# A change to a kernel

A Trainium2 kernel in Tile. Each change is traced through the code before it is run; then its result is given, and at the end why.

## The inputs

From the reference program:

~~~python
D_MODEL = 2048
BATCH = 1
SEQ = 512
DEPTH = 1
HEAD_DIM = 128
D_MIX = D_MODEL
FOX_HEADS = 8
NSA_HEADS = 8
NSA_KV_HEADS = 2
NSA_GROUP = NSA_HEADS // NSA_KV_HEADS
CMP_LEN = 32
CMP_STRIDE = 16
CMP_HIDDEN = 2 * HEAD_DIM
SLC_LEN = 64
SLC_TOPK = 16
WINDOW = 512
Q_BLOCK = 128
D_FF = ((8 * D_MODEL // 3 + 255) // 256) * 256
ROPE_THETA = 10000.0
NORM_EPS = 1e-6
MASK_VALUE = -1e30
SEL_BONUS = 1e6
D_IN = (3 * FOX_HEADS * HEAD_DIM + FOX_HEADS + NSA_HEADS * HEAD_DIM
        + 6 * NSA_KV_HEADS * HEAD_DIM + 3 * NSA_HEADS)
kernel_name = "hymba_fox_nsa_adaln_block"
_drawn_inputs = setup_inputs
def setup_inputs(seed: int = 0) -> dict:
    key = jax.random.key(seed)
    ks = jax.random.split(key, 24)
    f32 = jnp.float32
    nrm = lambda k, shape, s: jax.random.normal(k, shape, f32) * s
    L = DEPTH
    x = jax.random.normal(ks[0], (BATCH, SEQ, D_MODEL), f32)
    c = jax.random.normal(ks[1], (BATCH, D_MODEL), f32)
    offset = jax.random.randint(ks[2], (BATCH, 1), 0, 1024, dtype=jnp.int32)
    positions = offset + jnp.arange(SEQ, dtype=jnp.int32)[None, :]
    return {
        "x": x,
        "c": c,
        "positions": positions,
        "w_ada": nrm(ks[3], (L, D_MODEL, 6 * D_MODEL), 0.5 * D_MODEL ** -0.5),
        "b_ada": nrm(ks[4], (L, 6 * D_MODEL), 0.02),
        "norm_attn": 1.0 + nrm(ks[5], (L, D_MODEL), 0.02),
        "norm_ffn": 1.0 + nrm(ks[6], (L, D_MODEL), 0.02),
        "w_in": nrm(ks[7], (L, D_MODEL, D_IN), D_MODEL ** -0.5),
        "b_fgate": 2.0 + nrm(ks[8], (L, FOX_HEADS), 0.5),
        "cmp_pos": nrm(ks[9], (L, CMP_LEN, HEAD_DIM), 0.02),
        "w_kc1": nrm(ks[10], (L, CMP_LEN * HEAD_DIM, CMP_HIDDEN), (CMP_LEN * HEAD_DIM) ** -0.5),
        "w_kc2": nrm(ks[11], (L, CMP_HIDDEN, HEAD_DIM), CMP_HIDDEN ** -0.5),
        "w_vc1": nrm(ks[12], (L, CMP_LEN * HEAD_DIM, CMP_HIDDEN), (CMP_LEN * HEAD_DIM) ** -0.5),
        "w_vc2": nrm(ks[13], (L, CMP_HIDDEN, HEAD_DIM), CMP_HIDDEN ** -0.5),
        "beta_fox": 1.0 + nrm(ks[14], (L, FOX_HEADS * HEAD_DIM), 0.02),
        "beta_nsa": 1.0 + nrm(ks[15], (L, NSA_HEADS * HEAD_DIM), 0.02),
        "w_out": nrm(ks[16], (L, D_MIX, D_MODEL), D_MIX ** -0.5),
        "w_gate": nrm(ks[17], (L, D_MODEL, D_FF), D_MODEL ** -0.5),
        "w_up": nrm(ks[18], (L, D_MODEL, D_FF), D_MODEL ** -0.5),
        "w_down": nrm(ks[19], (L, D_FF, D_MODEL), D_FF ** -0.5),
        "final_norm": 1.0 + nrm(ks[20], (D_MODEL,), 0.02),
    }
def setup_inputs(seed=0):
    import zlib
    import numpy as np
    out = dict(_drawn_inputs(seed))
    spreads = {}
    factors = {'norm_attn': 8.0,
     'norm_ffn': 8.0,
     'cmp_pos': 8.0,
     'beta_fox': 8.0,
     'beta_nsa': 8.0,
     'final_norm': 2.878}
    for name, (base, spread) in spreads.items():
        noise = np.random.default_rng([zlib.crc32(name.encode()), seed]).standard_normal(out[name].shape)
        drawn = base * np.exp(spread * noise) if base else spread * noise
        out[name] = __import__('jax').numpy.asarray(drawn.astype(out[name].dtype))
    for name, factor in factors.items():
        out[name] = (out[name] * factor).astype(out[name].dtype)
    return out
~~~

## The kernel

This version passes the check below. Parts that the changes do not touch are left out, as marked.

~~~python
from contextlib import ExitStack
import numpy as np
import concourse.bass as bass
import concourse.tile as tile
from concourse import mybir
from concourse._compat import with_exitstack
F32 = mybir.dt.float32
F32R = mybir.dt.float32r
I32 = mybir.dt.int32
AF = mybir.ActivationFunctionType
OP = mybir.AluOpType
AX = mybir.AxisListType
P = 128
T = 512
NT = T // P
D = 2048
ND = D // P
DFF = 5632
HD = 128
FH = 8
# ... lines 21 to 27 left out
R_C, R_D, R_F, R_V = 1.0, 1.0, 1.0, 0.6
SCALE = HD ** -0.5
NCMP = 31
C_QF, C_KF, C_VF, C_FL = 0, 1024, 2048, 3072
# ... lines 32 to 60 left out
    for _ in range(3):
# ... lines 62 to 68 left out
def hymba_block(ctx: ExitStack, tc: tile.TileContext, x, c, positions, w_ada, b_ada, norm_attn,
# ... lines 70 to 73 left out
    w_ada, w_in, w_out = w_ada[0], w_in[0], w_out[0]
    w_gate, w_up, w_down = w_gate[0], w_up[0], w_down[0]
    w_kc1, w_kc2, w_vc1, w_vc2 = w_kc1[0], w_kc2[0], w_vc1[0], w_vc2[0]
    def pool(stack, name, bufs=1, **kw):
        return stack.enter_context(tc.tile_pool(name=name, bufs=bufs, **kw))
    con = pool(ctx, "con")
    aw = ExitStack()
    act = pool(aw, "act")
    wts = pool(aw, "wts")
    pk = ExitStack()
# ... lines 84 to 86 left out
    def uid(s):
        n_uid[0] += 1
        return f"{s}_{n_uid[0]}"
    SETS = {"mm": 4, "s": 3, "o": 1}
    BANKS_A = ["mm"] * 4
    BANKS_B = ["s", "s", "s", "o"]
    ctx.enter_context(tc.manual_schedule(engines={mybir.EngineType.SP}))
    def bank(tag, shape=(P, T)):
        return ps.tile(list(shape), F32, tag=tag, name=uid("ps" + tag), bufs=SETS[tag])
    def split_ap(t):
        return t.bitcast(F32)
# ... lines 98 to 101 left out
    md = ExitStack()
    mid = pool(md, "mid")
    st = ExitStack()
    early = pool(st, "early")
    st.enter_context(tc.manual_schedule())
    crow = early.tile([ND, P], F32, name="crow")
# ... lines 108 to 125 left out
    bfg = con.tile([P, FH], F32, name="bfg")
    nc.gpsimd.dma_start(bfg, b_fgate.to_broadcast([P, FH]))
    sl = con.tile([P, ND], F32, name="sl")
    se = con.tile([P, ND], F32, name="se")
    b = bank("o")
    nc.tensor.transpose(b[:, 0:ND], crow, ident[0:ND, 0:ND])
    crow = b[:, 0:ND]
    nc.scalar.activation(se, crow, AF.Exp, scale=-1.0)
# ... lines 134 to 148 left out
    def rows_of(r, tag, s):
        b = bank(tag)
        for t in range(NT):
            nc.tensor.matmul(b[:, t * P:(t + 1) * P], r[:, t:t + 1].to_broadcast([P, P]), ident,
                             start=True, stop=True)
        nc.scalar.copy(s, b)
        return s
    ssq = con.tile([P, NT], F32, name="ssq")
    ssq4 = early.tile([P, NT, 4], F32, name="ssq4")
    xT = early.tile([P, ND, T], F32, name="xT")
    tags = BANKS_A + BANKS_B
    for t in range(NT):
        for g in range(4):
            src = xtok[t, g // 2][:, g % 2, :]
            b = bank(tags[(t * 4 + g) % 8], (P, 4, P))
# ... lines 164 to 176 left out
    b = bank("s")
    nc.tensor.transpose(b[:, 0:P], rows1, ident)
    nc.vector.tensor_copy(vec[:, 0:P], b[:, 0:P])
    b = bank("s")
# ... lines 181 to 184 left out
    beta = vec[:, 128:144]
    fin = vec[:, 144:160]
    posT = vec[:, 160:192]
    rstd1 = rows_of(rstd_of(ssq, D, "rs1"), "mm", early.tile([P, T], F32, name="rstd1"))
    mod = con.tile([P, 96], F32, name="mod")
    spare, n_split = [], [0]
    def load_w(parts, ct, nk=2, extra=None, src=None, width=T, bufs=3):
        return fetch_w(parts, ct, nk, extra, src, width, bufs)()
    def fetch_w(parts, ct, nk=2, extra=None, src=None, width=T, bufs=3):
# ... lines 194 to 196 left out
        for part, n in parts:
            nc.sync.dma_start(wr[:, :, w:w + n], part(ct * nk * P, nk))
            w += n
        held = []
        def high():
            n_split[0] += 1
            if spare and n_split[0] % 3 == 0:
                both = spare[0].tile([P, 2, nk, width], F32R, tag="wx", name=uid("wx"), bufs=1)
# ... lines 205 to 209 left out
            if extra is not None:
                e = extra[:, ct * nk:(ct + 1) * nk, :]
                todo.append((slice(w, w + e.shape[2]), e))
            held.extend((wh, wl, todo))
# ... lines 214 to 217 left out
        def low(sc, v):
            nc.vector.tensor_tensor(held[1][:, :, sc], v, split_ap(held[0])[:, :, sc], op=OP.subtract)
# ... lines 220 to 227 left out
        def high_now():
            early_high.append(1)
# ... lines 230 to 232 left out
    def cols(wd, c0, n):
        def f(r0, nk):
            return wd[r0:r0 + nk * P, c0:c0 + n].rearrange("(k p) n -> p k n", p=P)
        return (f, n)
    def cols2(wd, c0, step, cnt, n):
        return [cols(wd, c0 + i * step, n) for i in range(cnt)]
    def mm_ws(dst, wh, wl, k, w0, ah, al, first, last):
        w = slice(w0, w0 + P)
        nc.tensor.matmul(dst, wh[:, k, w], ah, start=first, stop=False)
        nc.tensor.matmul(dst, wh[:, k, w], al, start=False, stop=False)
        nc.tensor.matmul(dst, wl[:, k, w], ah, start=False, stop=last)
    def mm_as(dst, wh, wl, ah, al, first, last, **kw):
        nc.tensor.matmul(dst, ah, wh, start=first, stop=False, **kw)
        nc.tensor.matmul(dst, al, wh, start=False, stop=False, **kw)
        nc.tensor.matmul(dst, ah, wl, start=False, stop=last, **kw)
    def gemm(parts, a, nchunk, outs, extra=None, order=None, n_ada=0, n_cmp=0, n_att=0, k0=0, k1=None,
             hook=None, start=0, first=()):
        order = list(range(nchunk)) if order is None else order
# ... lines 251 to 257 stand in the diff
                for k in range(2):
                    i = ct * 2 + k
                    piece(wh, wl, k, a[order[i]], i == start, i == nchunk - 1)
                if 2 * n + 2 in (len(pieces) - len(pieces) % 2, 2 * len(pieces)):
                    att.run(n_att)
            if hook is not None:
                hook(ct)
    def ahead(parts, ct=0, extra=None):
        w = load_w(parts, ct, extra=extra)
        return [lambda: w]
    def bank_pieces(out):
        kind, w0, n, b = out
        def ws(wh, wl, k, ahl, first, last):
            mm_ws(b, wh, wl, k, w0, *ahl, first, last)
        def tok(t):
            ts = slice(t * P, (t + 1) * P)
            def f(wh, wl, k, ahl, first, last):
                ah, al = ahl[0][:, ts], ahl[1][:, ts]
                if kind == "as":
                    mm_as(b[t][:, 0:n], wh[:, k, w0:w0 + n], wl[:, k, w0:w0 + n], ah, al, first, last)
                else:
                    pick = [v[:, k, 0:3 * P].rearrange("p (a b) -> p a b", b=P)[:, 0::2, :]
                            if kind == "as02" else v[:, k, w0:w0 + n] for v in (wh, wl)]
                    mm_as(b[t // 2][:, t % 2, :], pick[0], pick[1], ah, al,
                          first and t % 2 == 0, last, skip_group_check=True)
            return f
        return [ws] if kind == "ws" else [tok(t) for t in range(NT)]
    class Attention:
        def __init__(self):
            self.queue, self.wait, self.pv, self.credit = [], [], None, 0.0
        def step(self):
            if self.pv is not None:
# ... lines 290 to 295 left out
            if self.queue:
                it = self.queue.pop(0)
                it[0]()
                self.wait.append(it)
# ... lines 300 to 311 left out
    side_ada, side_cmp = [], []
    def pump(side, n):
        while n and side:
            try:
                next(side[0])
                n -= 1
            except StopIteration:
                side.pop(0)
    def ada_block(pl, sec, j, width=512, nj=2):
        acc = pl.tile([P, width], F32, tag="acc", name=uid("acc"), bufs=1)
        c0 = sec * D + j * width
        src = w_ada[:, c0:c0 + width].rearrange("(q p) n -> p q n", p=P)
        n = width // P
        for q0 in range(0, ND, nj):
            wr = wts.tile([P, nj, width], F32, tag="wr", name=uid("ad"), bufs=3)
            nc.sync.dma_start(wr, src[:, q0:q0 + nj, :])
            for q in range(nj):
                s = sl[:, q0 + q:q0 + q + 1]
                if q0 + q == 0:
                    nc.vector.tensor_scalar(acc, wr[:, q, :], s, None, op0=OP.mult)
                else:
                    nc.vector.scalar_tensor_tensor(acc, wr[:, q, :], s, acc, op0=OP.mult, op1=OP.add)
            yield
        b = bank("s")
        for i in range(n):
            nc.tensor.matmul(b[:, i:i + 1], acc[:, i * P:(i + 1) * P], one_col, start=True, stop=True,
                             skip_group_check=True)
        m0 = sec * ND + j * n
        nc.vector.tensor_tensor(mod[:, m0:m0 + n], b[:, 0:n], b_mod[:, m0:m0 + n], op=OP.add)
    a_vec = con.tile([P, 2, ND], F32, name="a_vec")
    def scale_vec(which, i0, n):
        s0 = (1 if which == 0 else 4) * ND + i0
        nv = n_attn if which == 0 else n_ffn
        nc.vector.scalar_tensor_tensor(a_vec[:, which, i0:i0 + n], mod[:, s0:s0 + n], 1.0,
                                       nv[:, i0:i0 + n], op0=OP.add, op1=OP.mult)
    def act_tile(name, i):
        h = act.tile([P, T], F32R, tag="ah", name=uid(name + "h"), bufs=ND)
        l = act.tile([P, T], F32R, tag="al", name=uid(name + "l"), bufs=ND)
        return h, l
    def modulate(which, i, src, rb, pl):
        return modulate_b(*modulate_a(which, i, src, rb, pl))
    def modulate_a(which, i, src, rb, pl):
        sh = mod[:, (0 if which == 0 else 3) * ND + i:(0 if which == 0 else 3) * ND + i + 1]
        t = pl.tile([P, T], F32, tag="mt", name=uid("mt"), bufs=2)
        nc.vector.scalar_tensor_tensor(t, src, a_vec[:, which, i:i + 1], rb, op0=OP.mult, op1=OP.mult)
        h, l = act_tile("u", i)
        nc.scalar.activation(h, t, AF.Identity, bias=sh)
        return h, l, t, sh
    def modulate_b(h, l, t, sh):
        nc.vector.scalar_tensor_tensor(l, t, sh, split_ap(h), op0=OP.add, op1=OP.subtract)
        return h, l
    cosT = sinT = None
    def tables():
        nonlocal cosT, sinT
        cosT = mid.tile([P, T], F32, tag="cos", name="cosT")
        sinT = mid.tile([P, T], F32, tag="sin", name="sinT")
# ... lines 368 to 371 left out
        for dst, turn in ((sinT, 0.0), (cosT, 0.25)):
            kk = mid.tile([P, T], F32, tag="wx", name=uid("kk"))
# ... lines 374 to 377 left out
            nc.vector.tensor_scalar(kk, kk, MAGIC, None, op0=OP.subtract)
# ... lines 379 to 391 left out
    S0 = [bank(t) for t in BANKS_B]
    S1 = [bank("mm") for _ in range(3)]
    p_qn = [cols(w_in, C_QN, 512)]
    p_cmp = [cols(w_in, C_KC, 512)]
    p_s1 = [cols(w_in, C_KS, 256), cols(w_in, C_KW, 128)]
    part = None
    u = []
    NJ = ND // 2
    HJ = NJ // 2
# ... lines 401 to 406 left out
    def unit(w, k, i, n, m, outs):
        return lambda: bank_pieces(("ws", m * P, P, outs[m]))[0](w[0], w[1], k, u[i], i == 0, i == n - 1)
    def units(w, pr, outs, n):
        return [unit(w, k, 2 * pr + k, n, m, outs) for k in range(2) for m in range(len(outs))]
    def keep_half():
        nonlocal part
        part = mid.tile([P, 4, T], F32, tag="wx", name="part")
# ... lines 414 to 418 left out
        S0[:] = [bank(t) for t in BANKS_B]
    xsp = dram.tile([ND, P, T], F32, name="xsp")
# ... lines 421 to 428 left out
    tiles, accs, rows, sums, halves, fetched, todo = {}, {}, {}, {}, {}, {}, []
# ... lines 430 to 432 left out
    while step < SLOTS + 8 or todo:
        j, r = divmod(step, 8)
        if j < NJ:
            tiles[step] = early.tile([P, 2, T], F32, tag="adw", name=uid("ad"), bufs=ADW)
            for i, sec in ((0, 1), (1, 0)):
                c0 = sec * D + j * 256
# ... lines 439 to 445 left out
        if 1 < j <= NJ and i < len(fetched[j - 1]):
            w = fetched[j - 1][i]()
            halves.setdefault(j - 1, []).append(w)
            pr = 2 * (j - 1 - HJ) + i // 2
# ... lines 450 to 464 left out
        if 0 <= n < SLOTS and on_pe(n):
            jj, q = n // 8, 2 * (n % 8) + 1
            first = n == 0 or not on_pe(n - 1)
            if first:
                rows[jj] = bank("mm")
            nc.tensor.matmul(rows[jj], sl[:, q:q + 1].to_broadcast([P, P]), tiles[n][:, 1, :],
                             start=first, stop=not on_pe(n + 1))
# ... lines 472 to 476 left out
        if n is not None:
            jj = n // 8
            sums[jj] = bank("mm")
            for av, one in ((rows.pop(jj), one_col[0:1, :]), (accs.pop(jj), one_col)):
                for i in range(4):
                    nc.tensor.matmul(sums[jj][:, i:i + 1], av[:, i * P:(i + 1) * P], one,
                                     start=one is not one_col and i == 0, stop=one is one_col,
                                     skip_group_check=True)
        n = due(step, 1)
        if n is not None:
            jj = n // 8
            for k2, sec in ((0, 1), (1, 0)):
                m0 = sec * ND + 2 * jj
# ... lines 490 to 496 left out
        if n is not None:
            u.extend([modulate_b(*h) for h in pend])
            jj = n // 8
            if jj == 0:
                halves[0].append(fetched[0][1]())
            if jj < HJ:
                todo += units(halves[jj][0], jj, S0, ND // 2) + units(halves[jj][1], jj, S1, ND)
            if jj == HJ - 1:
                todo.append(keep_half)
        n = due(step, 3 if step < SLOTS else 2)
        if n is not None and n // 8 >= HJ:
            todo += units(halves[n // 8][1], n // 8, S1, ND)
        for _ in range(3 if step >= 8 * HJ + LAGS[3] else 1 + (len(todo) > KEEP)):
# ... lines 510 to 514 left out
        if step == SLOTS + 6:
            z_first = [fetch_w(p_qn, HJ + i) for i in range(3)]
            w = z_first[0]()
            z_first[0] = lambda w=w: w
    for i in range(ND):
        nc.sync.dma_start(xsp[i], xT[:, i, :])
    st.close()
    at = ExitStack()
    pa = pool(at, "pa")
    pb = pool(at, "pb")
    ca = pa.tile([P, K_ALL - K_CM], F32, name="ca")
    cmask, cneg = ca[:, 0:P], ca[:, P:]
    def sc_tile(name):
        return pa.tile([P, T], F32, tag="sc", name=uid(name), bufs=5)
    def pair(tag, bufs, name, shape=(P, T)):
        return (pa.tile(list(shape), F32R, tag=tag + "h", name=uid(name + "h"), bufs=bufs),
                pa.tile(list(shape), F32R, tag=tag + "l", name=uid(name + "l"), bufs=bufs))
    def roped(src, dst, scale, ct, snt, n):
        sw = sc_tile("sw")[:, 0:n]
        r = sc_tile("r")[:, 0:n]
        nc.scalar.activation(sw[0:64], src[64:128], AF.Copy, scale=scale)
        nc.scalar.activation(sw[64:128], src[0:64], AF.Copy, scale=scale)
        nc.vector.scalar_tensor_tensor(r, src, scale, ct, op0=OP.mult, op1=OP.mult)
# ... lines 538 to 541 left out
        nc.vector.tensor_tensor(l, r, split_ap(h), op=OP.subtract)
    def evac_pair(src, dst, scale=None):
        h, l = dst
        if scale is None:
            nc.scalar.copy(h, src)
            nc.vector.tensor_tensor(l, src, split_ap(h), op=OP.subtract)
        else:
            nc.scalar.activation(h, src, AF.Copy, scale=scale)
            nc.vector.scalar_tensor_tensor(l, src, scale, split_ap(h), op0=OP.mult, op1=OP.subtract)
# ... lines 551 to 558 left out
    def v_banks():
        return [bank("mm", (P, 2, 256)) for _ in range(2)]
    def v_evac(bks):
        vt = v_tiles()
        for i in range(2):
            evac_pair(bks[i], (vt[0][:, 2 * i:2 * i + 2, :], vt[1][:, 2 * i:2 * i + 2, :]))
        return vt
    def q_tmp(name):
        return pa.tile([P, T], F32, tag="qh", name=uid(name), bufs=6)
    kch = pa.tile([P, 2, 32], F32R, name="kch")
    kcl = pa.tile([P, 2, 32], F32R, name="kcl")
    vch = pa.tile([P, 2, P], F32R, name="vch")
    vcl = pa.tile([P, 2, P], F32R, name="vcl")
    def compress(which, w1, w2d):
        hb = bank("s", (P, 256))
        for s in range(2):
            if s == 0:
                both = mid.tile([P, 2, 16, 64], F32R, tag="wx", name=uid("cA"))
# ... lines 577 to 580 left out
            for g in range(2):
                raw = q_tmp("cr").rearrange("p (l b) -> p l b", b=32)
# ... lines 583 to 587 left out
            for l0 in range(16 * s, 16 * s + 16, 2):
                wr = sc_tile("w1")
                nc.sync.dma_start(wr.rearrange("p (l n) -> p l n", n=256),
                                  w1[l0 * P:(l0 + 2) * P, :].rearrange("(l p) n -> p l n", p=P))
                w = pair("k", 6, "w1")
# ... lines 593 to 601 left out
        ht = pa.tile([P, 2, 2, 32], F32, name=f"ht{which}")
        nc.vector.memset(ht, 0.0)
        g1 = q_tmp("g1")[0:63, 0:256]
        g2 = q_tmp("g2")[0:63, 0:256]
        nc.scalar.copy(g1, hb[0:63])
        nc.vector.tensor_tensor(g2, g1, g1, op=OP.mult)
        nc.vector.tensor_scalar(g2, g2, 0.044715 * GC, GC, op0=OP.mult, op1=OP.add)
        nc.vector.tensor_tensor(g2, g2, g1, op=OP.mult)
        nc.scalar.activation(g2, g2, AF.Tanh)
        nc.vector.tensor_scalar(g2, g2, 1.0, 0.5, op0=OP.add, op1=OP.mult)
        nc.vector.tensor_tensor(g2, g1, g2, op=OP.mult)
        yield
        b = bank("s", (P, 2, 64))
# ... lines 615 to 618 left out
        if which == 0:
            b = bank("s", (P, 2, 32))
            for m in range(2):
                nc.tensor.matmul(b, w2[:, m, :], ht[:, m], start=m == 0, stop=m == 1)
            sw = q_tmp("kcsw")[:, 0:64].rearrange("p (g b) -> p g b", b=32)
            kr = pa.tile([P, 2, 32], F32, name="kcr")
# ... lines 625 to 632 left out
            nc.vector.tensor_tensor(kcl, kr, split_ap(kch), op=OP.subtract)
        else:
            for g in range(2):
                b = bank("s", (P, P))
                for m in range(2):
                    hr = pa.tile([P, 4, 32], F32, tag="hr", name=uid("hr"), bufs=1)
                    nc.vector.tensor_copy(hr, ht[:, m, g:g + 1, :].to_broadcast([P, 4, 32]))
                    nc.tensor.matmul(b, hr.rearrange("p a b -> p (a b)"), w2[:, m, :],
                                     start=m == 0, stop=m == 1)
                evac_pair(b, (vch[:, g, :], vcl[:, g, :]))
        yield
    def z_qn(g, nxt, **kw):
        Z = [bank("mm") for _ in range(4)]
        gemm([cols(w_in, C_QN + 512 * g, 512)], u, ND, [("ws", i * P, P, Z[i]) for i in range(4)], **kw)
        w = nxt()
# ... lines 648 to 667 stand in the diff
    nc.sync.dma_start(tri, cst[:, K_TRI:K_TRI + T])
    zsm = pa.tile([P, NT, 32], F32, name="zsm")
    vn = {0: v_tiles()}
    for t in range(NT):
        nc.scalar.copy(zsm[:, t, :], bks[t][:, 256:288])
        evac_pair(bks[t][:, 0:256], (vn[0][0][:, t, :], vn[0][1][:, t, :]))
    lf = pa.tile([P, NT, 8], F32, name="lf")
    la = pa.tile([P, NT, 8], F32, name="la")
    lb = pa.tile([P, NT, 8], F32, name="lb")
    nc.vector.tensor_tensor(lf, zsm[:, :, 0:8], bfg[:, None, :].to_broadcast([P, NT, 8]), op=OP.add)
    nc.scalar.activation(la, lf, AF.Abs)
    nc.scalar.activation(la, la, AF.Exp, scale=-1.0)
    nc.scalar.activation(la, la, AF.Ln, bias=1.0)
    nc.vector.tensor_scalar(lb, lf, 0.0, None, op0=OP.min)
    nc.vector.tensor_tensor(lf, lb, la, op=OP.subtract)
    gate = pa.tile([P, NT, 24], F32, name="gate")
    nc.scalar.activation(gate, zsm[:, :, 8:32], AF.Exp, scale=-1.0)
    nc.vector.tensor_scalar(gate, gate, 1.0, None, op0=OP.add)
    nc.vector.reciprocal(gate, gate)
    b = bank("s")
    for t in range(NT):
        nc.tensor.matmul(b[0:8, t * P:], lf[:, t, :], tri[:, 0:T - t * P],
                         start=t == 0, stop=t == NT - 1)
    cumd = dram.tile([8, 4, T], F32, name="cumd")
    cum = [pa.tile([8, T], F32R, tag="sc", name=f"cum{i}", bufs=5) for i in range(4)]
    nc.scalar.copy(cum[0], b[0:8, :])
    nc.vector.tensor_tensor(cum[1], b[0:8, :], split_ap(cum[0]), op=OP.subtract)
    for i in range(2):
        nc.vector.tensor_scalar(cum[2 + i], split_ap(cum[i]), -1.0, None, op0=OP.mult)
    for i in range(4):
        nc.gpsimd.dma_start(cumd[:, i, :], split_ap(cum[i]))
# ... lines 699 to 705 stand in the diff
        box = {}
        def score(t):
            def f():
                n = (t + 1) * P
                qs = slice(t * P, n)
                s = bank("s")[:, 0:n]
                nc.tensor.matmul(s, qp[0][:, qs], kp[0][:, 0:n], start=True, stop=False)
                nc.tensor.matmul(s, qp[0][:, qs], kp[1][:, 0:n], start=False, stop=False)
                nc.tensor.matmul(s, qp[1][:, qs], kp[0][:, 0:n], start=False, stop=bias is None)
                if bias is not None:
                    L, R, r0 = bias
                    nc.tensor.matmul(s, L[r0:r0 + 4, qs], R[r0:r0 + 4, 0:n], start=False, stop=True)
                nc.vector.tensor_tensor(s[:, qs], s[:, qs], cs[:, K_NEG:K_NEG + P], op=OP.add)
                mx = pa.tile([P, 1], F32, tag="mx", name=uid("mx"), bufs=4)
                ls = pa.tile([P, 1], F32, tag="ls", name=uid("ls"), bufs=4)
# ... lines 721 to 724 left out
                if gcol is not None:
# ... lines 726 to 729 left out
        def flip(t):
            def f():
# ... lines 732 to 734 left out
                tb = bank("s", (P, NT, P))
# ... lines 736 to 739 left out
        def pv():
            if first:
                obank["o"] = bank("o")
                if pre is not None:
                    pre(obank["o"])
            n = 3 * NT
            for i, (vi, pi, k) in enumerate([(vi, 0, k) for k in range(NT) for vi in range(2)]
                                            + [(0, 1, k) for k in range(NT)]):
                nc.tensor.matmul(obank["o"][:, k * P:], vp[vi][:, k, v0:v0 + P],
                                 box["hl"[pi]][:, 4 * k:3 * k + NT, :], start=first and pre is None and i == 0,
                                 stop=pv_done is not None and i == n - 1)
            if pv_done is not None:
                pv_done(obank["o"])
        return [(score(t), flip(t), pv if t == NT - 1 else None) for t in range(NT)]
    def head_out(grp, h):
        def f(ob):
# ... lines 756 to 758 left out
            if h == 0:
                osum[grp] = [pa.tile([P, T], F32, tag="osum", name=f"osum{grp}")]
                nc.scalar.activation(osum[grp][0], ob, AF.Square)
# ... lines 762 to 764 left out
            if grp == 0 and h == FH - 1:
                osum[grp].append(sq)
            else:
                nc.gpsimd.tensor_tensor(osum[grp][0], osum[grp][0], sq, op=OP.add)
        return f
    def sum_rstd(tiles, n, tag, name, b=None):
        b = bank(tag) if b is None else b
        for i, a in enumerate(tiles):
            for t in range(NT):
                nc.tensor.matmul(b[:, t:t + 1], a[:, t * P:(t + 1) * P], one_col, start=i == 0 and t == 0,
                                 stop=i == len(tiles) - 1, skip_group_check=True)
        return rstd_of(b[:, 0:NT], n, name)
    def nsa_items(g):
        box = {}
        def score(t):
            def f():
                qs = slice(t * P, (t + 1) * P)
                sb = bank("s", (P, 4, 32))
# ... lines 783 to 791 left out
                m4 = pa.tile([P, 4], F32, tag="m4", name=uid("m4"), bufs=2)
                nc.vector.tensor_reduce(m4, p, axis=AX.X, op=OP.max)
                nc.vector.tensor_tensor(p, p, m4.unsqueeze(2).to_broadcast([P, 4, 32]), op=OP.subtract)
# ... lines 795 to 803 left out
        def flip(t):
            def f():
# ... lines 806 to 808 left out
                tb = bank("s", (P, P))
# ... lines 810 to 828 left out
    bks = v_banks()
    bkk = bank("mm")
    gemm(p_v1, u, ND, [("ws", P, P, bkk), ("as02", 0, 2 * P, bks)], n_ada=1, n_att=R_C, first=w_v1)
    w_q1 = ahead([cols(w_in, C_QN + 512, 512)])
    kn["w", 1] = pair("k", 6, "kn")
    roped(bkk, kn["w", 1], 1.0, cosT, sinT, T)
    vn[1] = v_evac(bks)
    p_qk = [[cols(w_in, c + 256 * pr, 256) for c in (C_QF, C_KF)] for pr in range(4)]
    w_qk = z_qn(1, lambda: ahead(p_qk[0]), n_ada=1, n_att=R_D, first=w_q1)
# ... lines 838 to 841 left out
    def mix_chunk(src, i, rb):
        (nc.gpsimd if i >= FH or i % 2 else nc.vector).tensor_tensor(src, src, rb, op=OP.mult)
        h, l = act_tile("y", i)
        nc.scalar.activation(h, src, AF.Copy, scale=beta[:, i:i + 1])
        nc.vector.scalar_tensor_tensor(l, src, beta[:, i:i + 1], split_ap(h), op0=OP.mult, op1=OP.subtract)
        y[i] = (h, l)
    def reload(i):
        o = sc_tile("or")
        nc.sync.dma_start(o, osp[i])
        return o
    def mix_nsa():
        while "r" not in rs_n:
            yield
        rb = rows_of(rs_n["r"], "s", q_tmp("rbn"))
        yield
        for h in range(NH):
            mix_chunk(reload(8 + h), 8 + h, rb)
            yield
# ... lines 860 to 869 stand in the diff
        for i in range(2):
            q = pair("q", 6, "qf")
            evac_pair(Z[i], q, SCALE)
            k = pair("k", 6, "kf")
            evac_pair(Z[2 + i], k)
            qk.append((q, k))
        bks = v_banks()
        gemm(p_vf, u, ND, [("as2", 0, 256, bks)], n_ada=1, n_att=R_V,
             hook=mix_hook if pr == 3 else None, first=w_vf)
        if pr < 3:
            w_qk = ahead(p_qk[pr + 1])
        vf = v_evac(bks)
        if pr % 2 == 0:
            L = mid.tile([P, T], F32R, tag="cos", name=uid("L"))
            R = mid.tile([P, T], F32R, tag="sin", name=uid("R"))
            nc.vector.memset(split_ap(L), 1.0)
            nc.vector.memset(split_ap(R), 1.0)
            for i in range(4):
                h = 2 * pr + i
                nc.gpsimd.dma_start(split_ap(L)[32 * i:32 * i + 2, :], cumd[h, 0:2, :])
                nc.gpsimd.dma_start(split_ap(R)[32 * i + 2:32 * i + 4, :], cumd[h, 2:4, :])
        if pr == 0:
            att.queue.append((lambda: None,
                              lambda: rs_n.update(r=sum_rstd(osum[1], NH * HD, "s", "rsn")), None))
        for i in range(2):
            h = 2 * pr + i
            att.queue += branch_items(qk[i][0], qk[i][1], vf, i * P, None, (L, R, 32 * (h % 4)),
# ... lines 897 to 918 stand in the diff
    fs = ExitStack()
    ring1 = pool(fs, "ring1", side="right", reuse_waits="tile")
    rs = ExitStack()
    res = pool(rs, "res", side="right", reuse_waits="tile")
    wo = ExitStack()
    pf = sqp = pool(wo, "pf")
    hT = [res.tile([P, T], F32, name=f"hT{i}") for i in range(ND)]
    hsd = [dram.tile([P, T], F32, name=f"hsd{i}") for i in range(ND)]
    def add_sq(src, i, acc, name):
        if i == 0:
            acc["t"] = sqp.tile([P, T], F32, tag="osum", name=name)
            nc.scalar.activation(acc["t"], src, AF.Square)
# ... lines 931 to 935 left out
        else:
            sum_tok(acc, sq, False, i == ND - 1)
    def sum_tok(acc, a, first, last):
        for t in range(NT):
            nc.tensor.matmul(acc["b"][:, t:t + 1], a[:, t * P:(t + 1) * P], one_col, start=first and t == 0,
                             stop=last, skip_group_check=True)
    def res_add(i0, Z, sec, acc, name):
        for m in range(len(Z)):
            i = i0 + m
            nc.vector.scalar_tensor_tensor(hT[i], Z[m], mod[:, sec * ND + i:sec * ND + i + 1], hT[i],
                                           op0=OP.mult, op1=OP.add)
            if acc is not None:
                add_sq(hT[i], i, acc, name)
    KG, NG, HT = ND // 2, DFF // 256, T // 2
# ... lines 950 to 954 left out
    def w_load(s):
        g, k = divmod(s, KG)
        c = slice(g * HT, (g + 1) * HT)
        raw[s] = ring1.tile([P, 4, HT], F32, tag="raw", name=uid("raw"), bufs=6)
        nc.sync.dma_start(raw[s][:, 0:2, :], wu_v[:, :, k, c])
        nc.sync.dma_start(raw[s][:, 2:4, :], wg_v[:, :, k, c])
    def w_sums(s):
        f, t = raw[s], ring1.tile([P, 4, HT], F32, tag="sum", name=uid("sum"), bufs=2)
        nc.vector.tensor_tensor(t[:, 0:2, :], f[:, 1:3, :], f[:, 0:1, :].to_broadcast([P, 2, HT]), op=OP.add)
        nc.vector.tensor_tensor(t[:, 2, :], t[:, 0, :], f[:, 2, :], op=OP.add)
        nc.vector.tensor_tensor(t[:, 3, :], t[:, 2, :], f[:, 3, :], op=OP.add)
        sums[s] = t
    def x_high(s):
        hx[s] = ring1.tile([P, 3, HT], F32R, tag="hx", name=uid("hx"), bufs=3)
        nc.scalar.copy(hx[s], raw[s][:, 1:4, :])
    def x_low(s):
        lx[s] = ring1.tile([P, 3, HT], F32R, tag="lx", name=uid("lx"), bufs=4)
        nc.scalar.activation(lx[s], raw[s][:, 1:4, :], AF.Copy, scale=-1.0)
        nc.gpsimd.dma_start(split_ap(lx[s]), raw[s][:, 1:4, :], accum_op=OP.add)
# ... lines 974 to 976 left out
    def s_split(s):
# ... lines 978 to 980 left out
        nc.vector.tensor_tensor(ls[s], sums[s], split_ap(hs[s]), op=OP.subtract)
    V, tmix, ur = {}, {}, {}
    def u_raw(k):
        ur[k] = []
        for i in (k, k + KG):
            dst = hT[i] if k < 5 else ev.tile([P, T], F32, tag="ev", name=uid("ur"), bufs=6)
            nc.vector.scalar_tensor_tensor(dst, hT[i], a_vec[:, 1, i:i + 1], rb, op0=OP.mult, op1=OP.mult)
            ur[k].append(dst.rearrange("p (a b) -> p a b", b=HT))
    def u_mix(k, eng):
        a, b = ur[k]
        t = ring2.tile([P, 4, HT], F32, tag="tmix", name=uid("tmix"), bufs=2)
        eng.tensor_tensor(t[:, 0, :], a[:, 1, :], a[:, 0, :], op=OP.subtract)
        eng.tensor_tensor(t[:, 3, :], b[:, 1, :], t[:, 0, :], op=OP.subtract)
        eng.tensor_tensor(t[:, 2, :], b[:, 1, :], a[:, 1, :], op=OP.subtract)
        eng.tensor_tensor(t[:, 1, :], t[:, 3, :], b[:, 0, :], op=OP.subtract)
        tmix[k] = t
    def u_split(k):
# ... lines 998 to 1001 left out
        sa, sb = (mod[:, 3 * ND + i:3 * ND + i + 1] for i in (k, k + KG))
        for lo, n, v, sh in ((0, 1, a[:, 0:1, :], sa), (1, 2, b, sb), (3, 2, t[:, 0:2, :], None),
                            (5, 1, t[:, 2:3, :], dsh[:, k:k + 1]), (6, 1, t[:, 3:4, :], sb)):
            d = slice(lo, lo + n)
            if sh is None:
                nc.scalar.copy(h[:, d, :], v)
                nc.vector.tensor_tensor(l[:, d, :], v, split_ap(h)[:, d, :], op=OP.subtract)
            else:
                nc.scalar.activation(h[:, d, :], v, AF.Identity, bias=sh)
                nc.vector.scalar_tensor_tensor(l[:, d, :], v, sh, split_ap(h)[:, d, :], op0=OP.add, op1=OP.subtract)
# ... lines 1012 to 1034 left out
    def evac(g):
        g2, g1, u1, u2 = (ev_tile() for _ in range(4))
        tt = nc.vector.tensor_tensor
        nc.scalar.copy(g2, B["P1"])
        tt(g1, g2, B["P2"], op=OP.add)
        tt(g2, g2, B["P6"], op=OP.subtract)
        tt(u1, g2, B["P7"], op=OP.add)
        tt(g2, g2, B["P5"], op=OP.subtract)
        tt(u2, B["P5"], u1, op=OP.subtract)
        tt(g2, g2, B["P3"], op=OP.add)
        tt(u1, u1, B["P4"], op=OP.add)
        return g, g1, g2, u1, u2
    def glu(g, g1, g2, u1, u2):
        nc.scalar.activation(g1, g1, AF.Silu)
        nc.scalar.activation(g2, g2, AF.Silu)
        nc.vector.scalar_tensor_tensor(u1, u1, -1.0, g1, op0=OP.mult, op1=OP.mult)
        nc.vector.tensor_tensor(u2, u2, g2, op=OP.mult)
# ... lines 1052 to 1086 stand in the diff
    nc.vector.tensor_tensor(dsh, mod[:, 3 * ND + KG:4 * ND], mod[:, 3 * ND:3 * ND + KG], op=OP.subtract)
    r2 = rstd_of(hsum["b"][:, 0:NT], D, "rs2")
# ... lines 1089 to 1096 stand in the diff
    ev = pool(es, "ev", reuse_waits="tile")
    ring2 = pool(us, "ring2", reuse_waits="tile")
    upool = [pool(us, "u0", reuse_waits="tile")]
    ada5, acc5 = {}, {}
    def ada_load(n):
        j, q = divmod(n, 4)
        ada5[n] = ring2.tile([P, 4, HT], F32, tag="tmix", name=uid("ad"), bufs=2)
        c = slice(5 * D + j * HT, 5 * D + (j + 1) * HT)
        nc.sync.dma_start(ada5[n], w_ada[q * T:(q + 1) * T, c].rearrange("(q p) n -> p q n", p=P))
    def ada_add(n, i):
        j, q = n // 4, 4 * (n % 4) + i
        w, s1 = ada5[n][:, i, :], sl[:, q:q + 1]
        if q == 0:
# ... lines 1110 to 1113 left out
    def ada_sum(j):
# ... lines 1115 to 1119 left out
        m0 = 5 * ND + 2 * j
        nc.vector.tensor_tensor(mod[:, m0:m0 + 2], b[:, 0:2], b_mod[:, m0:m0 + 2], op=OP.add)
    rb = ps2.tile([P, T], F32, tag="y", name=uid("py"), bufs=8)
    for t in range(NT):
        nc.tensor.matmul(rb[:, t * P:(t + 1) * P], r2[:, t:t + 1].to_broadcast([P, P]), ident, start=True, stop=True)
    w_sums(3)
# ... lines 1126 to 1133 left out
    for s in range(S):
        g, k = divmod(s, KG)
        if s + 6 < S:
            w_load(s + 6)
        if s + 3 < KG:
            u_raw(s + 3)
            if s + 3 == KG - 1:
                rs.close()
                upool.append(pool(us1, "u1", side="right", reuse_waits="tile"))
# ... lines 1143 to 1148 left out
        if 4 <= s + 3 < S:
            x_low(s + 3)
        if 3 <= s + 2 < S:
            x_high(s + 2)
            if s + 2 > 3:
                w_sums(s + 2)
# ... lines 1155 to 1162 left out
        if k == KG - 1 and s < S - 1:
# ... lines 1164 to 1167 left out
            late.append(lambda e=e: glu(*e))
# ... lines 1169 to 1171 left out
    ft = ExitStack()
    hT = []
# ... lines 1174 to 1176 left out
    hT += [hp.tile([P, T], F32, name=f"hU{i}") for i in range(5)]
    wts = region("wts2")
    pf = region("pf2")
    f_pool = {("h", 0): region("fh0")}
    sqp = region("hp1")
    hT += [sqp.tile([P, T], F32, name=f"hU{i}") for i in range(5, ND)]
# ... lines 1183 to 1190 left out
    def banks4():
        which[0] ^= 1
        return [bank(t) for t in (BANKS_B if which[0] else BANKS_A)]
    def h_tile(i):
        r = pf.tile([P, T], F32, tag="hr", name=uid("hr"), bufs=8)
# ... lines 1196 to 1202 left out
        nc.vector.tensor_tensor(l, r, split_ap(h), op=OP.subtract)
        return h, l
    w_first = [fetch_w([cols(w_down, 0, 512)], 0)]
# ... lines 1206 to 1211 left out
    ms.close()
    kk.close()
    pk = ExitStack()
    ps = pool(pk, "ps3", space=bass.MemoryType.PSUM, reuse_waits="tile")
    a += [h_tile(i) for i in range(6, 12)]
    for p, ph in enumerate(phases):
# ... lines 1218 to 1220 left out
        for g in range(4):
            Z = banks4()
            def hook(ct):
                if p == 0 and ct == 2:
                    for i in range(4 * g, 4 * g + 4):
                        nc.sync.dma_start(hT[i], hsd[i])
                if p == 3 and g == 3 and ct == 2:
                    fsum["b"] = bank("o")
                    sum_tok(fsum, fsum["t"], True, False)
                if nxt and (ct % 2 or nk < 12):
                    b.append(h_tile(nxt.pop(0)))
            gemm([cols(w_down[P * ph[0]:], 512 * g, 512)], a, nk, [("ws", m * P, P, Z[m]) for m in range(4)],
                 hook=hook, first=w_first if p == 0 and g == 0 else ())
            res_add(4 * g, Z, 5, fsum if p == 3 else None, "fsum")
        a = b
    rf = rstd_of(fsum["b"][:, 0:NT], D, "rs3")
    for i in range(ND):
        nc.scalar.activation(hT[i], hT[i], AF.Copy, scale=fin[:, i:i + 1])
    for t in range(NT):
        for g in range(4):
            b = bank(tags[(t * 4 + g) % 8])
            for i in range(4):
                nc.tensor.transpose(b[:, i * P:(i + 1) * P], hT[4 * g + i][:, t * P:(t + 1) * P], ident)
            ot = pf.tile([P, T], F32, tag="hr", name=uid("ot"), bufs=8)
            if g % 2:
                nc.vector.tensor_scalar(ot, b, rf[:, t:t + 1], None, op0=OP.mult)
            else:
                nc.scalar.activation(ot, b, AF.Copy, scale=rf[:, t:t + 1])
# ... lines 1249 to 1252 left out
_INS = ["x", "c", "positions", "w_ada", "b_ada", "norm_attn", "norm_ffn", "w_in", "b_fgate", "cmp_pos",
        "w_kc1", "w_kc2", "w_vc1", "w_vc2", "beta_fox", "beta_nsa", "w_out", "w_gate", "w_up", "w_down",
        "final_norm"]
def kernel(**inputs):
# ... lines 1257 to 1260 left out
    for name in _INS + ["cst"]:
        a = _constants() if name == "cst" else np.ascontiguousarray(inputs[name])
        arrays[f"in_{name}_dram"] = a
        args.append(nc.dram_tensor(f"in_{name}_dram", a.shape, mybir.dt.from_np(a.dtype),
                                   kind="ExternalInput").ap())
    args.append(nc.dram_tensor("out_0_dram", (1, T, D), F32, kind="ExternalOutput").ap())
# ... lines 1267 to 1270 left out
~~~

## The check

Each version is built for the chip and then run in the instruction-level simulator with its race detector on. The run must end, and the outputs must be finite and agree with the reference within bounds. A version can fail by a data race, a semaphore race, a deadlock, NaN or inf, wrong values, a read of memory that it has not written, or a refusal by the build. The simulator fills memory that was never written with NaN and refuses most reads of bytes that still belong to an earlier tile. Tile gives a tile its slot at its first write; tiles of one tag take their slots in the order in which the code first writes them, while other ready work may be reordered; a deadlock over slots is found when the kernel is built.

## Change 1, to the kernel above

~~~diff
--- before.py
+++ after.py
@@ -251,7 +251,7 @@
         for ct in range(k0 // 2, (nchunk if k1 is None else k1) // 2):
             i = ct - k0 // 2
             wh, wl = first[i]() if i < len(first) else load_w(parts, order[2 * ct] // 2, extra=extra)
-            pump(side_ada, n_ada)
+            pump(side_ada, n_ada(ct) if callable(n_ada) else n_ada)
             pump(side_cmp, n_cmp if ct > 1 else ct)
             pieces = [x for o in outs for x in bank_pieces(o)]
             for n, piece in enumerate(pieces):
@@ -648,20 +648,24 @@
         if g == 0:
             for i in range(4):
                 nc.vector.tensor_tensor(part[:, i, :], part[:, i, :], Z[i], op=OP.add)
-        for i in range(4):
+        def rope(i):
             qn[4 * g + i] = pair("q", 6, "qn")
             roped(part[:, i, :] if g == 0 else Z[i], qn[4 * g + i], SCALE, cosT, sinT, T)
+        if g == 0:
+            return w, lambda ct: rope(ct) if ct < 4 else None
+        for i in range(4):
+            rope(i)
         return w
     wsm = pa.tile([P, T], F32, tag="osum", name="wsm").rearrange("p (k n) -> p k n", n=32)
     nc.sync.dma_start(wsm[:, :, 0:8], w_in[:, C_FL:C_FL + 8].rearrange("(k p) n -> p k n", p=P))
     nc.sync.dma_start(wsm[:, :, 8:32], w_in[:, C_GN:C_GN + 24].rearrange("(k p) n -> p k n", p=P))
     p_v0 = cols2(w_in, C_VS, 512, 2, P)
-    w_v0 = z_qn(0, lambda: ahead(p_v0, extra=wsm), k0=ND // 2, start=ND // 2, first=z_first)
+    w_v0, rope_hook = z_qn(0, lambda: ahead(p_v0, extra=wsm), k0=ND // 2, start=ND // 2, first=z_first)
     nc.sync.dma_start(ca, cst[:, K_CM:])
     side_cmp.append(compress(0, w_kc1, w_kc2))
     side_cmp.append(compress(1, w_vc1, w_vc2))
     bks = [bank("mm", (P, 288)) for _ in range(NT)]
-    gemm(p_v0, u, ND, [("as", 0, 288, bks)], extra=wsm, n_cmp=7, first=w_v0)
+    gemm(p_v0, u, ND, [("as", 0, 288, bks)], extra=wsm, n_cmp=7, first=w_v0, hook=rope_hook)
     p_v1 = cols2(w_in, C_VS + P, 256, 3, P)
     w_v1 = ahead(p_v1)
     tri = sc_tile("tri")
@@ -699,7 +703,7 @@
     pump(side_cmp, 1000)
     spare.append(mid)
     todo_ada = [(sec, j) for sec in (2, 3, 4) for j in range(4)]
-    side_ada.extend(ada_block(pa, sec, j) for sec, j in todo_ada[:9])
+    side_ada.extend(ada_block(pa, sec, j) for sec, j in todo_ada[:10])
     osp = dram.tile([FH + NH, P, T], F32, name="osp")
     osum = {}
     def branch_items(qp, kp, vp, v0, gcol, bias, pv_done, obank, first, pre=None):
@@ -860,10 +864,11 @@
     side_mix = [mix_nsa()]
     def mix_hook(ct):
         if ct >= 1:
-            pump(side_mix, 1 if ct == 1 else 2)
+            pump(side_mix, 1)
     for pr in range(4):
         Z = [bank("mm") for _ in range(4)]
-        gemm(p_qk[pr], u, ND, [("ws", i * P, P, Z[i]) for i in range(4)], n_ada=1, n_att=R_F, first=w_qk)
+        gemm(p_qk[pr], u, ND, [("ws", i * P, P, Z[i]) for i in range(4)],
+             n_ada=lambda ct: 1 + (pr > 1 and ct % 2), n_att=R_F, first=w_qk)
         p_vf = [cols(w_in, C_VF + 256 * pr, 256)]
         w_vf = ahead(p_vf)
         qk = []
@@ -897,22 +902,54 @@
                                       head_out(0, h), {}, True)
     while "r" not in rs_n:
         att.step()
-    pump(side_mix, 1000)
     def out_group(i0, n, tags):
         Z = [bank(t) for t in tags[:n]]
-        return [cols(w_out, i0 * P, n * P)], y, ND, [("ws", m * P, P, Z[m]) for m in range(n)]
+        return p_out[i0], y, ND, [("ws", m * P, P, Z[m]) for m in range(n)]
     order = list(range(8, 16)) + list(range(8))
-    g0 = out_group(0, 4, BANKS_A)
-    gemm(*g0, order=order, n_ada=1, n_att=1.25, k1=8)
+    groups = [(0, 4, BANKS_A), (4, 2, BANKS_B), (6, 4, BANKS_A), (10, 4, BANKS_B), (14, 2, BANKS_A)]
+    p_out = {i0: [cols(w_out, i0 * P, n * P)] for i0, n, _ in groups}
+    def load_out(i0, ct):
+        return load_w(p_out[i0], order[2 * ct] // 2)
+    def products(g, ct, w):
+        gemm(*g, order=order, k0=2 * ct, k1=2 * ct + 2, first=[lambda: w])
+    g0 = out_group(*groups[0])
+    gemm(*g0, order=order, n_ada=1, n_att=1.25, k1=8, hook=lambda ct: pump(side_mix, 2 if ct == 0 else 1000))
+    w1 = [load_out(4, ct) for ct in range(2)]
     att.drain()
-    rb = rows_of(sum_rstd(osum[0], FH * HD, "o", "rsf"), "o", q_tmp("rbf"))
-    fox = order[8:]
-    def fox_hook(ct):
-        for h in fox[2 * ct:2 * ct + 2]:
-            mix_chunk(reload(h), h, rb)
-    g1 = out_group(4, 2, BANKS_B)
-    gemm(*g1, order=order, n_ada=1, k1=8, hook=fox_hook)
     pump(side_ada, 1000)
+    ms = ExitStack()
+    ms.enter_context(tc.manual_schedule())
+    fox = {h: reload(h) for h in range(4)}
+    r = sum_rstd(osum[0], FH * HD, "o", "rsf")
+    g1 = out_group(*groups[1])
+    products(g1, 0, w1[0])
+    rb = rows_of(r, "o", q_tmp("rbf"))
+    w1.append(load_out(4, 2))
+    products(g1, 1, w1[1])
+    def fox_pair(h):
+        if h + 5 < FH:
+            for i in (h + 4, h + 5):
+                fox[i] = reload(i)
+        for i in (h, h + 1):
+            nc.vector.tensor_tensor(fox[i], fox[i], rb, op=OP.mult)
+        for i in (h, h + 1):
+            y[i] = act_tile("y", i)
+            nc.scalar.activation(y[i][0], fox[i], AF.Copy, scale=beta[:, i:i + 1])
+        for i in (h, h + 1):
+            nc.vector.scalar_tensor_tensor(y[i][1], fox[i], beta[:, i:i + 1], split_ap(y[i][0]),
+                                           op0=OP.mult, op1=OP.subtract)
+    fox_pair(0)
+    w1.append(load_out(4, 3))
+    products(g1, 2, w1[2])
+    fox_pair(2)
+    w0 = [load_out(0, 4)]
+    products(g1, 3, w1[3])
+    fox_pair(4)
+    w0.append(load_out(0, 5))
+    products(g0, 4, w0[0])
+    fox_pair(6)
+    w0.append(load_out(0, 6))
+    products(g0, 5, w0[1])
     spare.clear()
     at.close()
     md.close()
@@ -1052,35 +1089,47 @@
         nc.gpsimd.dma_start(hd[g][:, :, 0:HT], u1)
         nc.gpsimd.dma_start(hd[g][:, :, HT:], u2)
     hsum = {"n": 14}
-    side_ada.extend(ada_block(pf, sec, j) for sec, j in todo_ada[9:])
-    for i0, n, g in ((0, 4, g0), (4, 2, g1), (6, 4, BANKS_A), (10, 4, BANKS_B), (14, 2, BANKS_A)):
-        k0 = 8 if i0 < 6 else 0
-        if i0 >= 6:
-            g = out_group(i0, n, g)
-        def x_hook(ct):
-            if ct == k0 // 2 + 2:
+    side_ada.extend(ada_block(pf, sec, j) for sec, j in todo_ada[10:])
+    w, owed = w0[2], None
+    starts = [6, 4, 0, 0, 0]
+    n_ada = {4: range(4, 8), 6: range(8), 10: range(6)}
+    for n_grp, (i0, n, tags_) in enumerate(groups):
+        g = (g0, g1)[n_grp] if n_grp < 2 else out_group(i0, n, tags_)
+        c0 = starts[n_grp]
+        for ct in range(c0, 8):
+            if ct < 7:
+                nw = load_out(i0, ct + 1)
+            elif n_grp < 4:
+                nw = load_out(groups[n_grp + 1][0], starts[n_grp + 1])
+            pump(side_ada, ct in n_ada.get(i0, ()))
+            products(g, ct, w)
+            w = nw
+            if ct == c0 and owed is not None:
+                owed()
+            if ct == (7 if i0 == 0 else c0 + 2):
                 for i in range(i0, i0 + n):
                     nc.sync.dma_start(hT[i], xsp[i])
-            if i0 == 10 and 2 <= ct < 8:
-                w_load(ct - 2)
+            if i0 == 10 and ct >= 3:
+                w_load(ct - 3)
             if i0 == 14:
-                if ct == 2:
-                    hsum["b"] = bank("s")
-                    sum_tok(hsum, hsum["t"], True, False)
-                if 1 <= ct < 3:
-                    w_sums(ct - 1)
-                if 1 <= ct < 4:
-                    x_high(ct - 1)
-                if 1 <= ct < 5:
-                    x_low(ct - 1)
+                if ct == 0:
+                    w_load(5)
+                if ct in (1, 2, 5):
+                    w_sums({1: 0, 2: 1, 5: 2}[ct])
+                if ct in (1, 3, 5):
+                    x_high(ct // 2)
+                if ct in (2, 4, 6, 7):
+                    x_low((2, 4, 6, 7).index(ct))
                 if 3 <= ct < 5:
                     s_split(ct - 3)
                 if ct == 5:
-                    w_sums(2)
-        gemm(*g, order=order, k0=k0, hook=x_hook, n_ada=1)
-        res_add(i0, [o[3] for o in g[3]], 2, hsum, "hsum")
-        for i in range(i0, i0 + n):
-            nc.gpsimd.dma_start(hsd[i], hT[i])
+                    hsum["b"] = bank("s")
+                    sum_tok(hsum, hsum["t"], True, False)
+        def owed(i0=i0, n=n, g=g):
+            res_add(i0, [o[3] for o in g[3]], 2, hsum, "hsum")
+            for i in range(i0, i0 + n):
+                nc.gpsimd.dma_start(hsd[i], hT[i])
+    owed()
     pump(side_ada, 1000)
     scale_vec(1, 0, ND)
     dsh = con.tile([P, KG], F32, name="dsh")
@@ -1089,8 +1138,6 @@
     pk.close()
     wo.close()
     aw.close()
-    ms = ExitStack()
-    ms.enter_context(tc.manual_schedule())
     kk = ExitStack()
     ps2 = pool(kk, "ps2", space=bass.MemoryType.PSUM, reuse_waits="tile")
     es, us, us1 = ExitStack(), ExitStack(), ExitStack()
~~~

### Trace

1. The hunks in order.
   - `gemm`: `n_ada` may be a callable of `ct`.
   - `z_qn`: for g=0 the four `rope(i)` calls leave `z_qn` and run as hook ct=0..3 of the `p_v0` gemm. They touch `part` (`mid`, tag "wx"), two "sc" tiles each and one "qh"/"ql" pair each.
   - `todo_ada[:10]` replaces `[:9]`.
   - `mix_hook` pumps 1; the Q/K gemms pump `1 + (pr > 1 and ct % 2)`.
   - The output projection: weights loaded one ahead, g1 before g0's second half, fox tiles in "sc", `manual_schedule` opened earlier, and `w0[2]` carried past `md.close()`.
   - The group loop: own loads, `owed` evacuation, moved `w_load`, `x_high`, `x_low`, `w_sums`, `hsum["b"]`.
   - The later `ms` opening is removed.

2. Callable counts. `1 + (pr > 1 and ct % 2)` is 1+False=1 for pr 0 and 1, and 1 or 2 afterwards. `pump(side_ada, ct in ...)` gets False or True, and `n -= 1` takes True to 0. An ada block has 8 yields. Ten blocks need 80; v1 gives 8, qn group 1 gives 8, the Q/K gemms 8+8+12+12, the V gemms 32, so 88. Two blocks remain, 16 yields against 4+8+6=18. This closes.

3. The moved rope: who holds its slots? `keep_half` makes `part = mid.tile([P, 4, T], F32, tag="wx", name="part")`. `pool(... bufs=1 ...)` is the default, so tag "wx" has one slot. `compress` begins with `both = mid.tile([P, 2, 16, 64], F32R, tag="wx", ...)`, also in that one slot. Before the change all reads of `part` preceded `compress` in the code. Now `roped(part[:, i, :] ...)` for i=1,2,3 comes at hook ct=1,2,3.

4. The gemm by hand, with n_cmp=7 and `pump(side_cmp, n_cmp if ct > 1 else ct)`.
   - ct=0: pump 0, rope(0).
   - ct=1: pump 1. compress(0) starts: `both` wants "wx", and `q_tmp("cr")` takes "qh" tiles. Then rope(1).
   - ct=2: pump 7, then rope(2).
   - ct=3: pump 7, then rope(3).
   Fifteen nexts of compress(0) therefore stand before rope(3). The yields of the l0 loop are in left-out lines. The whole gemm makes 1+6*7=43 nexts for two generators of 16 l0 trips and at least two printed yields each, 36 in all, which fits one yield per trip.

5. Can `both` simply wait while rope overtakes? The first write of `both` needs the release of `part`, hence rope(3)'s reads. Ready work may be reordered, so rope(3) could run first, unless it needs a slot behind something that waits for `both`. rope(3) starts with `sw = sc_tile("sw")`, tag "sc", bufs=5, and tiles of one tag are first written in code order. Before it stand the `wr = sc_tile("w1")` tiles of every l0 trip traced so far.

6. Who frees those "w1" tiles? Each is split into `w = pair("k", 6, "w1")`, and a "k" pair is freed by the matmul that uses it. The product goes into `hb` with the compressed-input operand, which is `both` for s=0 (the matmul lines are left out; no other s=0 operand is printed). With six "k" slots, trips 1 to 6 fill them. Trip 7 cannot be split until a matmul has read `both`. Raw tiles of trips 7 to 11 fill the five "sc" slots, and trip 12 must be written before rope(3)'s `sw`. With one yield per trip, 14 or 15 trips precede rope(3).

7. Does the count survive two yields per trip? About 7 or 8 trips would then precede rope(3). The "k" slots are not all free: `kn["w", 1] = pair("k", 6, "kn")` shows that keys live in this tag, and `S1` holds three key blocks (`p_s1`: C_KS 256 wide, C_KW 128 wide) whose pairs come from earlier, in left-out lines. With three occupied, trips 1 to 3 are split, trips 4 to 8 hold all five "sc" slots, and `sw` waits again.

8. The cycle: rope(3) waits for an "sc" slot; the tile ahead waits for a split; the split waits for a "k" slot; that slot waits for a matmul reading `both`; `both` waits for `part`; `part` waits for rope(3). The SP queue stalls at the "w1" DMA as well. No printed line breaks it.

9. The mix pumps. At pr=3, ct=1 makes `rbn` and ct=2..7 make y[8]..y[13]. g0's hook ct=0 makes y[14] and y[15], and they are read at ct=3. This closes if "r" is known by then; roughly 73 queue items against over 100 steps suggests so.

10. Fox reloads in "sc". Four are loaded; in `fox_pair(0)` fox[4] takes the fifth slot and fox[5] waits for fox[0], whose DVE and ACT work needs nothing later on SP. With each engine in its own order there is no cycle. y[0] and y[1] exist before `products(g0, 4, ...)`.

11. `w0[2]` past `md.close()`. `high` uses `mid` when `n_split % 3 == 0`. The count: early 20 (8 half-qn and s1 loads, 12 later, inferred), z 4, v0 8, v1 8, qn1 8, Q/K and V 64, g0 4, g1 4, then w0 gives 121, 122, 123. 123 is a multiple of 3, so `w0[2]` would sit in `mid`, read after `md.close()`. The first `pf` write is at i0=4, after that read in the code, so whether this fails rests on unseen builder behaviour. It is a second risk.

12. The group loop. raw loads 0..4 at ct=3..7 of i0=10 and load 5 at i0=14 fill six "raw" slots. `x_low` needs its raw tile only. `owed` runs after the next group's first products, which use the other bank set. `hsum["b"]` is allocated at ct=5 of i0=14, after the previous `owed` at ct=0. No fault found.

13. Ranking. The slot cycle around tag "wx" comes first and is met while the build assigns slots; it depends on left-out yield positions but holds for both placements tried. The carried `w0[2]` comes later. The forecast is a deadlock.

Verdict before the run: it deadlocks (chance of passing: 21 in 100).

### Result

The version deadlocked.

~~~text
DeadlockException: Deadlock detected!
Tile R_958_5088 (needed by I-5090, InstMemset from kernel.py::891) is waiting for a slot of tag 'sin' of pool 'mid' (bufs=1); all of that tag's slots are held by sinT_425.
Tile L_957_5087 (needed by I-5089, InstMemset from kernel.py::890) is waiting for a slot of tag 'cos' of pool 'mid' (bufs=1); all of that tag's slots are held by cosT_424.
Tile cA_305_1676 (needed by I-1679, InstTensorCopy from kernel.py::546) is waiting for a slot of tag 'wx' of pool 'mid' (bufs=1); all of that tag's slots are held by part_915.
Tile w1h_325_1767 (needed by I-1769, InstTensorCopy from kernel.py::546) is waiting for a slot of tag 'kh' of pool 'pa' (bufs=6); all of that tag's slots are held by knh_267_1459, knh_271_1470, knh_275_1481, w1h_316_1731, w1h_319_1743, w1h_322_1755.
Tile r_339_1840 (needed by I-1843, InstTensorScalarPtr from kernel.py::537) is waiting for a slot of tag 'sc' of pool 'pa' (bufs=5); all of that tag's slots are held by sw_338_1839, w1_324_1765, w1_327_1777, w1_330_1789, w1_333_1801.
If the tiles on a line above must be live at the same time, raise bufs= for their tag or give some of them another tag.
  line 1314, in kernel: with tile.TileContext(nc) as tc:
~~~

## Trying a fix

Step 8 names the cycle, on step 7's three occupied keys: `cA_305` waits for `part_915`, `w1h_325` for a "kh" slot, and rope's `r_339` for "sc", held by `sw_338` and four "w1" tiles. Every rope must precede `compress`. Step 11 leaves its risk, and step 12 one more lifetime slip.

~~~diff
--- before.py
+++ after.py
@@ -253,5 +253,5 @@
             wh, wl = first[i]() if i < len(first) else load_w(parts, order[2 * ct] // 2, extra=extra)
             pump(side_ada, n_ada(ct) if callable(n_ada) else n_ada)
-            pump(side_cmp, n_cmp if ct > 1 else ct)
+            pump(side_cmp, n_cmp if ct > 1 else 0)
             pieces = [x for o in outs for x in bank_pieces(o)]
             for n, piece in enumerate(pieces):
@@ -653,5 +653,5 @@
             roped(part[:, i, :] if g == 0 else Z[i], qn[4 * g + i], SCALE, cosT, sinT, T)
         if g == 0:
-            return w, lambda ct: rope(ct) if ct < 4 else None
+            return w, lambda ct: [rope(i) for i in range(2 * ct, min(2 * ct + 2, 4))]
         for i in range(4):
             rope(i)
@@ -949,7 +949,7 @@
     products(g0, 4, w0[0])
     fox_pair(6)
+    spare.clear()
     w0.append(load_out(0, 6))
     products(g0, 5, w0[1])
-    spare.clear()
     at.close()
     md.close()
@@ -1093,5 +1093,5 @@
     w, owed = w0[2], None
     starts = [6, 4, 0, 0, 0]
-    n_ada = {4: range(4, 8), 6: range(8), 10: range(6)}
+    n_ada = {4: range(4, 8), 6: range(8), 10: range(4), 14: (1,)}
     for n_grp, (i0, n, tags_) in enumerate(groups):
         g = (g0, g1)[n_grp] if n_grp < 2 else out_group(i0, n, tags_)
~~~

Ropes finish at ct=1; `compress` starts at ct=2. Clearing `spare` earlier keeps split 123 out of closing `mid`. The last ada block's 16 yields end at i0=10, ct=3; its tail at ct=4 wanted a fourth "s" bank beside three held by Z, so it moves to i0=14, ct=1, after `owed`. Unseen "wh" buffer counts and the longer manual schedule remain risks, but passing is likelier. Chance of passing: 68 in 100.

The patched version passed the check.

The run confirms that the cycle is cured; the patched version was not run on a chip. "Every rope must precede" is too strong: a second "wx" slot, space permitting, would also cut it. "The last ada block's 16 yields" are two blocks' eight each. Split 123 rests on an inferred count, and neither extra hunk was tested alone. The ropes now come after two steps of the `p_v0` gemm instead of four, and `compress` loses one pump.

## Why change 1 failed

Tiles of one tag are first written in code order, as the check's text says. With one slot, a later tile must not come before the last read of the earlier one when that read itself needs slots held by work behind the later tile. Before the change, `z_qn` made all four ropes before `compress` was queued, and that order protected `part`.

On a chip. The build stops while the instructions are being ordered, so no program exists and nothing reaches a chip.

The trace in hindsight. Steps 3 to 8 decided it, with the right cycle. The stop comes one rope earlier than forecast, at rope(2). Step 7, "`sw` waits again", is false for the reported stop: `sw_338` holds the fifth "sc" slot and `r_339` waits, after seven trips. Step 6, "14 or 15 trips precede rope(3)": the ids put one yield before the first trip, so 15 nexts give at most 14. Its "trips 1 to 6 fill them" is false as well: the message shows three `knh` tiles in "kh" slots, as step 7 supposed, so trip 4 (`w1h_325`) is the first that cannot be split. The yield places and the matmul edge rested on left-out lines.

Step 11's count to 123 rests on an inferred 20; the patched version clears `spare` before that load. Step 2's "This closes" counts yields but not where the tail falls, and step 12's "No fault found" misses it: the tail at ct=4 of i0=10 asks for an "s" bank while Z holds all three. That is read from the printed lines; no run showed it.

To carry over. When reads of a tile in a one-slot tag are moved into a hook, list what the loop allocates between the hook calls. A later tile of that tag must not come before the last read if that read needs slots of other tags held by work that waits for the later tile.
